# A change to a kernel

A Trainium2 kernel in raw Bass. Each change is traced through the code before it is run; then its result is given, and at the end why.

## The inputs

From the reference program:

~~~python
D_MODEL = 1024
BATCH = 1
SEQ = 128
DEPTH = 2
DEC_BATCH = 1
DEC_SEQ = 256
PAST_LEN = 128
GRID_W = 64
EPS = 1e-6
NEG_BIG = -1e30
ATTN_QBLK = 128
A_HEADS = 4
A_DIM = 32
ROPE_BASE = 10000.0
B_HEADS = 4
B_DK = 64
B_DV = 64
B_CHUNK = 32
C_HEADS = 4
C_DIM = 64
NA_WIN_H = 8
NA_WIN_W = 16
NA_QW = 16
NA_KW = NA_QW + NA_WIN_W
D_GROUPS = 4
D_GROUP_DIM = 64
A_W = A_HEADS * 2 * A_DIM
B_KW = B_HEADS * B_DK
B_VW = B_HEADS * B_DV
C_W = C_HEADS * C_DIM
D_W = D_GROUPS * D_GROUP_DIM
MIX_W = A_W + B_VW + C_W + D_W
PROJ_SPLITS = (A_W, A_W, A_W, B_KW, B_KW, B_KW, B_VW, B_VW, C_W, C_W, C_W, D_W)
PROJ_W = 3 * A_W + 3 * B_KW + 2 * B_VW + 3 * C_W + D_W
N_EXPERTS = 16
N_GROUPS = 4
TOP_K = 2
D_EXPERT = 512
kernel_name = "hybrid_dit_prefix_step"
_drawn_inputs = setup_inputs
def setup_inputs(seed: int = 0) -> dict:
    key = jax.random.key(seed)
    ks = jax.random.split(key, 26)
    f32 = jnp.float32
    nrm = lambda k, shape, s: jax.random.normal(k, shape, f32) * s
    return {
        "x_prompt": nrm(ks[0], (BATCH, SEQ, D_MODEL), 1.0),
        "x_sample": nrm(ks[1], (DEC_BATCH, DEC_SEQ, D_MODEL), 1.0),
        "cache_diff_k": nrm(ks[2], (DEC_BATCH, DEPTH, A_HEADS, PAST_LEN, 2 * A_DIM), 1.0),
        "cache_diff_v": nrm(ks[3], (DEC_BATCH, DEPTH, A_HEADS, PAST_LEN, 2 * A_DIM), 1.0),
        "cache_na_k": nrm(ks[4], (DEC_BATCH, DEPTH, C_HEADS, PAST_LEN, C_DIM), 1.0),
        "cache_na_v": nrm(ks[5], (DEC_BATCH, DEPTH, C_HEADS, PAST_LEN, C_DIM), 1.0),
        "state_hgrn": nrm(ks[6], (DEC_BATCH, DEPTH, 2, B_HEADS, B_DK, B_DV), 0.5),
        "c": nrm(ks[7], (DEC_BATCH, D_MODEL), 1.0),
        "c_ctx": nrm(ks[8], (D_MODEL,), 1.0),
        "norm1_g": 1.0 + nrm(ks[9], (DEPTH, D_MODEL), 0.05),
        "norm2_g": 1.0 + nrm(ks[10], (DEPTH, D_MODEL), 0.05),
        "ada_w": nrm(ks[11], (DEPTH, D_MODEL, 6 * D_MODEL), 0.5 * D_MODEL ** -0.5),
        "ada_b": nrm(ks[12], (DEPTH, 6 * D_MODEL), 0.02),
        "w_in": nrm(ks[13], (DEPTH, D_MODEL, PROJ_W), D_MODEL ** -0.5),
        "w_out": nrm(ks[14], (DEPTH, MIX_W, D_MODEL), MIX_W ** -0.5),
        "diff_lambda": nrm(ks[15], (DEPTH, 4, A_DIM), 0.1),
        "diff_subln_g": 1.0 + nrm(ks[16], (DEPTH, 2 * A_DIM), 0.05),
        "hgrn_lb_logits": nrm(ks[17], (DEPTH, 2, B_KW), 0.5),
        "hgrn_norm_g": 1.0 + nrm(ks[18], (DEPTH, B_DV), 0.05),
        "na_rpb": nrm(ks[19], (DEPTH, C_HEADS, 2 * NA_WIN_H - 1, 2 * NA_WIN_W - 1), 0.5),
        "router_w": nrm(ks[20], (D_MODEL, N_EXPERTS), D_MODEL ** -0.5),
        "router_b": nrm(ks[21], (N_EXPERTS,), 0.01),
        "moe_w_gate": nrm(ks[22], (DEPTH, N_EXPERTS, D_MODEL, D_EXPERT), D_MODEL ** -0.5),
        "moe_w_up": nrm(ks[23], (DEPTH, N_EXPERTS, D_MODEL, D_EXPERT), D_MODEL ** -0.5),
        "moe_w_down": nrm(ks[24], (DEPTH, N_EXPERTS, D_EXPERT, D_MODEL), D_EXPERT ** -0.5),
        "final_norm_g": 1.0 + nrm(ks[25], (D_MODEL,), 0.05),
    }
def setup_inputs(seed=0):
    import zlib
    import numpy as np
    out = dict(_drawn_inputs(seed))
    spreads = {}
    factors = {'state_hgrn': 8.0, 'hgrn_norm_g': 4.049}
    for name, (base, spread) in spreads.items():
        noise = np.random.default_rng([zlib.crc32(name.encode()), seed]).standard_normal(out[name].shape)
        drawn = base * np.exp(spread * noise) if base else spread * noise
        out[name] = __import__('jax').numpy.asarray(drawn.astype(out[name].dtype))
    for name, factor in factors.items():
        out[name] = (out[name] * factor).astype(out[name].dtype)
    return out
~~~

## The kernel

This version passes the check below. Parts that the changes do not touch are left out, as marked.

~~~python
import math
from contextlib import ExitStack
import numpy as np
import concourse.bass as bass
from concourse import mybir
F32 = mybir.dt.float32
U32 = mybir.dt.uint32
ALU = mybir.AluOpType
ACT = mybir.ActivationFunctionType
AX = mybir.AxisListType.X
P = 128
D = 1024
KC = D // P
L = 2
NT = 3
T = NT * P
H = 4
HP = 2
GRID_W = 64
# ... lines 20 to 24 left out
SLOTS = 4
BLK = 4096
LEVELS = [64, 32, 16, 8, 4, 2, 1]
NLEV = len(LEVELS)
# ... lines 29 to 31 left out
RPB_H, RPB_W = 15, 31
RPER = 2 * GRID_W - 1
ADA_FIRST = [0, 1, 2, 3]
# ... lines 35 to 43 left out
PRE = [[("ada", 0, j) for j in ADA_FIRST if l == 0] + [("win", l, j) for j in WIN_ORDER]
       + [("ada", m, j) for m, j in BETWEEN[l]] + [("wout", l, j) for j in range(2)] for l in range(L)]
# ... lines 46 to 49 left out
ATT = ([("A", 0, h) for h in range(H)] + [("C", 0, h) for h in range(H)]
       + [(m, t, h) for m in "AC" for t in (1, 2) for h in range(H)])
# ... lines 52 to 57 left out
def filler_jobs(l, at):
    n = filler(l, at)
# ... lines 60 to 63 left out
def filler(l, at):
    kind, i = at
# ... lines 66 to 69 left out
def pipelined(blocks):
    jobs = []
    for n, (l, j) in enumerate(blocks):
        jobs += [("row", l, j)] + ([("mod", *blocks[n - 1])] if n else [])
    return jobs + [("mod", *blocks[-1])]
def b_jobs(l, n):
    u, h2 = n // 2, n % 2
    jobs = [("kd", l, u)] if h2 == 0 else []
    jobs += [("gram", l, u, h2, g) for g in range(4)] + ([("kv", l, u)] if h2 == 0 else [])
    return jobs + filler_jobs(l, ("B", n))
def layer_jobs(l):
    jobs = pipelined([(0, j) for j in ADA_FIRST]) if l == 0 else []
    jobs += [("hT", 2 * l, k) for k in range(KC)]
    jobs += [("bq", l, 0), ("bq", l, 1)] + [("av", l, t) for t in range(NT)]
    jobs += [("z", l, d, hp) for d in range(2) for hp in range(HP)]
    jobs += [("bvg", l, t) for t in range(NT)] + [("aqk", l, t) for t in range(NT)]
    jobs += b_jobs(l, 0) + b_jobs(l, 1) + [("cq", l, hp) for hp in range(HP)]
    jobs += b_jobs(l, 2) + b_jobs(l, 3) + [("ck", l, hp) for hp in range(HP)] + b_jobs(l, 4) + b_jobs(l, 5)
    jobs += [("cvdu", l, 0), ("cvdu", l, 1)] + b_jobs(l, 6) + b_jobs(l, 7) + [("cvdu", l, 2)]
    jobs += [("du", l, c, w) for c in range(2) for w in range(2)] + [("dy", l, c) for c in range(2)]
    jobs += [("cc", l), ("nk", l)]
    for n in range(NSLOT_PROJ, BSLOTS):
        jobs += b_jobs(l, n)
    jobs += [("bo", l, t, h2) for t in range(NT) for h2 in range(2)]
    jobs += [("aT", l, w, hp) for w in range(2) for hp in range(HP)]
    for i in range(len(ATT) + 3):
        if i < len(ATT):
            jobs += [("sc", l, i, m) for m in range(2 if ATT[i][0] == "A" else 1)]
        if 0 <= i - 2 < len(ATT):
            jobs += [("pT", l, i - 2)]
        if i >= 3:
# ... lines 101 to 107 stand in the diff
    return jobs
def place_jobs():
    place, n, uses = {}, 0, [0] * BANKS
    for l in range(L):
# ... lines 112 to 120 left out
def hybrid_step(nc, x_prompt, x_sample, cache_diff_k, cache_diff_v, cache_na_k, cache_na_v, state_hgrn, ada_w, ada_b,
                w_in, w_out, diff_lambda, diff_subln_g, hgrn_norm_g, router_w, router_b, moe_w_gate, moe_w_up,
                moe_w_down, final_norm_g, params, rpb_pad, consts, masks, slots0, outs):
    y_prompt, y_sample, new_diff_k, new_diff_v, new_na_k, new_na_v, new_state = outs
    place = place_jobs()
    with ExitStack() as ctx:
        def sb(name, shape, dt=F32):
            return ctx.enter_context(nc.sbuf_tensor(name, shape, dt))
        def sem(name):
            return ctx.enter_context(nc.semaphore(name))
        ring = sb("ring", [P, SLOTS, BLK])
        x = sb("x", [P, NT, D])
        hT = sb("hT", [P, KC, T])
        gate = sb("gate", [P, 2, D])
        big = sb("big", [P, 7168])
# ... lines 136 to 141 left out
        bias = sb("bias", [P, H, 2, 4, GRID_W])
        cachek = sb("cachek", [P, 4, H, 64])
# ... lines 144 to 150 left out
        gsub = sb("gsub", [P, 2, L, 64])
# ... lines 152 to 161 left out
        def carve(buf, at, *shape):
            names = "abcde"[:len(shape)]
            v = buf[:, at:at + int(np.prod(shape))]
            if len(shape) == 1:
                return v
            return v.rearrange(f"p ({' '.join(names)}) -> p {' '.join(names)}", **dict(zip(names, shape)))
        def strided(v, offset, *dims):
            return bass.AP(v.tensor, v.offset + offset, [list(v.ap[0])] + [list(d) for d in dims])
        tok = carve(big, 0, NT, PTOK)
        cqT = carve(big, NT * PTOK, HP, T)
        ckT = carve(big, NT * PTOK + HP * T, HP, 4 * P)
        xn = carve(big, 0, NT, D)
        htok = carve(big, 0, NT, D)
        ybuf = carve(big, NT * D, 2, D)
# ... lines 176 to 182 stand in the diff
        aqT = carve(bbuf, 0, HP, T)
        akT = carve(bbuf, HP * T, HP, 4 * P)
        oA = carve(bbuf, HP * T + HP * 4 * P, NT * H, 64)
        oC = carve(bbuf, HP * T + HP * 4 * P + NT * H * 64, NT * H, 64)
# ... lines 187 to 194 left out
        oB = carve(dbuf, 10 * T, NT * H, 64)
        squares = carve(mprod[:, :, :].rearrange("p a b -> p (a b)"), 0, NT * H, 64)
        xg = carve(dbuf, 0, 2, D)
        hTg = carve(dbuf, 2 * D, KC, P)
        zTg = carve(dbuf, 2 * D + KC * P, FC, P)
        mflat = mprod[:, :, :].rearrange("p a b -> p (a b)")
        diag = carve(mflat, 0, 2, 4, P)
        rows = gate[:, 0, :].rearrange("p (b n) -> p b n", b=2)
        lamt = carve(mflat, 0, L, 4, 32)
        Ud = carve(hT[:, :, :].rearrange("p a b -> p (a b)"), 0, 2, 768)
        nkout = carve(rtmp, 0, H, 64)
# ... lines 206 to 216 left out
        namask = cst(GRID_W)
# ... lines 218 to 225 left out
        par_lb = carve(par, 2 * L * KC + 48 * L, L, 4)
# ... lines 227 to 235 left out
        lbt, omlb = tmp(L, 4), tmp(L, 4)
        lam = tmp(L)
# ... lines 238 to 244 left out
        lbe = tmp(L, 4)
        lbm = tmp(4)
        lm2 = tmp(L, 2)
        lme = tmp(L, 2)
# ... lines 249 to 264 left out
        full = [sem(f"bank{b}_filled") for b in range(BANKS)]
        free = [sem(f"bank{b}_read_out") for b in range(BANKS)]
        landed = [sem(f"slot{s}_landed") for s in range(SLOTS)]
        d_x, d_const, d_par, d_row, d_out = (sem(n) for n in ("x_landed", "consts_landed", "params_landed", "rows_landed", "outputs_stored"))
# ... lines 269 to 275 stand in the diff
        sync_passed, pool_passed = sem("sync_passed"), sem("pool_passed")
        ov = [{k: sem(f"ov{l}_{k}") for k in ("weights_landed", "tensor", "vector", "scalar", "list_landed", "gathered", "stored")} for l in range(L)]
        table = nc.dram_tensor("slot_table", (NE * T, 4), U32, kind="Internal").ap()
        hrow = nc.dram_tensor("hidden_rows", (T, D), F32, kind="Internal").ap()
        yrow = nc.dram_tensor("expert_rows", (2 * T, D), F32, kind="Internal").ap()
        skew = nc.dram_tensor("skew_rows", (L * H * RPB_H, GRID_W, RPER), F32, kind="Internal").ap()
        d_cache, d_state, d_bias, d_fin = (sem(n) for n in ("cache_landed", "state_landed", "bias_landed", "final_gain_landed"))
        ch_dve, ch_act, ch_pool = (sem(n) for n in ("vector_step", "scalar_step", "pool_step"))
        s_expc, s_sc, s_lbl, s_lbe = (sem(n) for n in ("exp_c_ready", "silu_c_ready", "init_exponents_ready", "init_exps_ready"))
        s_ss, s_ms, s_ln, s_xn = (sem(n) for n in ("sumsq_ready", "meansq_ready", "rstd_guess_ready", "xnorm_ready"))
        s_mod, s_e, s_f, s_lf = (sem(n) for n in ("modulation_ready", "exp_z_ready", "forget_ready", "log_forget_ready"))
        s_q, s_diff, s_dec, s_X, s_att = (sem(n) for n in ("q_ready", "exponents_ready", "decays_ready", "operands_ready", "b_scores_ready"))
        s_rope, s_bias, s_mx, s_pr, s_w = (sem(n) for n in ("rope_done", "bias_masked", "neg_max_ready", "c_latent_probs_ready", "weights_ready"))
        s_pss, s_pln, s_post = (sem(n) for n in ("sub_meansq_ready", "sub_rstd_guess_ready", "subnorm_ready"))
        s_diag, s_sq, s_rstd = sem("gate_diagonals_ready"), sem("head_squares_ready"), sem("head_rstd_ready")
        s_x, s_rl, s_re, s_gates, s_y = (sem(n) for n in ("residual_done", "logits_ready", "router_exp_ready", "gates_ready", "result_ready"))
# ... lines 292 to 299 left out
        def ready(eng, job, i=0):
            b, nth = bank(job, i)
            eng.wait_ge(full[b], nth)
            return ps[:, b, :]
# ... lines 304 to 306 left out
        def release(eng, ins, job, i=0):
# ... lines 308 to 311 left out
        for l in range(L):
# ... lines 313 to 316 left out
            for j in range(2):
                last_job[("wout", l, j)] = ("wo", l, j, NT - 1)
        EXPERT_LAST = ["a", "u", "dn1"]
        def exponents(eng, step, l, u):
            t, hp = UNITS[u]
            c2, out = C2[:, hp, t, :], dec[u % 2]
            for n, m in enumerate(LEVELS):
# ... lines 324 to 326 left out
                step(eng.tensor_tensor(strided(out, n * 2 * P + m, [P, 2], [M, nb], [1, m]), right, ref, ALU.subtract))
                step(eng.tensor_tensor(strided(out, n * 2 * P, [P, 2], [M, nb], [1, m]), ref, left, ALU.subtract))
            at = NLEV * 2 * P
            step(eng.tensor_copy(out[:, at:at + P], c2[:, 1:129]))
            step(eng.tensor_copy(out[:, at + 3 * P:at + 4 * P], c2[:, 129:257]))
            step(eng.tensor_scalar(out[:, at + P:at + 2 * P], c2[:, 129:257], -1.0, c2[:, 257:258], ALU.mult, ALU.add))
            step(eng.tensor_scalar(out[:, at + 2 * P:at + 3 * P], c2[:, 1:129], -1.0, c2[:, 128:129], ALU.mult, ALU.add))
            eng.tensor_copy(out[:, at + 4 * P:at + 4 * P + 2], strided(c2, 128, [129, 2])).then_inc(s_diff, 1)
            eng.wait_ge(s_diff, l * len(UNITS) + u + 1)
        def gate_of(e):
            at = slice(e, e + 1) if isinstance(e, int) else bass.ds(e, 1)
# ... lines 338 to 347 left out
        def _(sp):
            sp.dma_start(par[:, :], params).then_inc(d_par, 16)
            for l in range(L):
                for i_n, (kind, m, j) in enumerate(PRE[l]):
# ... lines 352 to 357 left out
                    if kind == "ada":
                        src = ada_w[m, :, j * 512:(j + 1) * 512]
                    elif kind == "win":
                        src = w_in[l, :, j * 512:(j + 1) * 512]
                    else:
                        src = w_out[l, :, j * 512:(j + 1) * 512]
                    sp.dma_start(ring[:, n % SLOTS, :].rearrange("p (k n) -> p k n", k=KC),
                                 src.rearrange("(k p) n -> p k n", p=P)).then_inc(landed[n % SLOTS], 16)
# ... lines 366 to 368 left out
                def expert_block(e, i, q, first):
                    slot = (len(PRE[l]) + q) % SLOTS
                    if first and q < SLOTS:
                        ready(sp, last_job[PRE[l][len(PRE[l]) - SLOTS + q]])
                    else:
                        back = q - SLOTS
                        ready(sp, (EXPERT_LAST[back % 3], l), i * EXP_PER_BODY + back // 3)
                        if not first:
                            sp.wait_ge(d_par, 16)
                    src = (gview, uview, dview)[q % 3][e]
                    dst = ring[:, slot, :].rearrange("p (k n) -> p k n", k=(KC, KC, FC)[q % 3])
                    sp.dma_start(dst, src).then_inc(landed[slot], 16)
# ... lines 381 to 386 left out
                ready(sp, ("dn1", l), NE - 1)
                sp.wait_ge(s_ovt, l + 1)
                n_ov = sp.value_load(ovt[0:1, 0:1], min_val=0, max_val=MAXOV)
                with sp.If(n_ov > 0):
                    with sp.Fori(0, n_ov) as r:
                        e = sp.value_load(ovt[0:1, bass.ds(r + 1, 1)], min_val=0, max_val=NE - 1)
# ... lines 393 to 403 left out
        def _(pool):
            n_pool = [0]
            def step(ins):
                n_pool[0] += 1
                ins.then_inc(ch_pool, 1)
                pool.wait_ge(ch_pool, n_pool[0])
            pool.dma_start(const[:, :], consts).then_inc(d_const, 16)
            pool.dma_start(mflat[:, 0:L * 128], diff_lambda.rearrange('l a d -> (l a d)').partition_broadcast(P)).then_inc(d_row, 16)
            pool.dma_start(gsub[:, 0, :, :], diff_subln_g.partition_broadcast(P)).then_inc(d_row, 16)
            pool.dma_start(gsub[:, 1, :, :], hgrn_norm_g.partition_broadcast(P)).then_inc(d_row, 16)
            pool.dma_start(mk[:, :, :], masks.rearrange("p (g n) -> p g n", g=GRAM)).then_inc(d_tabs, 16)
# ... lines 415 to 421 stand in the diff
                for n, src in enumerate((cache_diff_k, cache_diff_v, cache_na_k, cache_na_v)):
                    pool.dma_start(cachek[:, n, :, :], src[0, l].rearrange("h p d -> p h d")).then_inc(d_cache, 16)
                for hp in range(HP):
# ... lines 425 to 441 stand in the diff
                    pool.wait_ge(d_st, 16 * HP * 2 * l)
                    pool.wait_ge(d_out, 16 * 4 * l)
                qk = tok[:, 1:3, 0:512]
                for t in range(2):
# ... lines 446 to 448 left out
                    sn = ropes[:, t, :].unsqueeze(1).broadcast_to([P, 16, 16])
                    step(pool.tensor_tensor(rr[:, :, :, 0], pr[:, :, :, 1], sn, ALU.mult))
                    step(pool.tensor_tensor(rr[:, :, :, 1], pr[:, :, :, 0], sn, ALU.mult))
                    step(pool.tensor_tensor(v, v, ropec[:, t, :].unsqueeze(1).broadcast_to([P, 16, 32]), ALU.mult))
                    step(pool.tensor_tensor(pr[:, :, :, 0], pr[:, :, :, 0], rr[:, :, :, 0], ALU.subtract))
                    step(pool.tensor_tensor(pr[:, :, :, 1], pr[:, :, :, 1], rr[:, :, :, 1], ALU.add))
                pool.engine_nop().then_inc(s_rope, 1)
                def later_exponents(u):
                    ready(pool, ("gram", l, u - 2, 1, 3))
# ... lines 458 to 463 stand in the diff
                                   tok[:, 0, c0:c0 + 256].rearrange("p (h d) -> p h d", h=H)).then_inc(d_out, 16)
                moved(pool, ("nk", l))
                pool.dma_start(new_na_k[0, l].rearrange("h p d -> p h d"), nkout).then_inc(d_out, 16)
                moved(pool, ("kv", l, 0))
# ... lines 468 to 472 left out
                for n, o_ in enumerate((oB, oA)):
# ... lines 474 to 483 left out
                    step(pool.tensor_tensor(o_, o_, rs[:, r0:r0 + 12].unsqueeze(2).broadcast_to([P, 12, 64]), ALU.mult))
                    ins = pool.tensor_tensor(o_, o_, gsub[:, 1 - n, l, :].unsqueeze(1).broadcast_to([P, 12, 64]), ALU.mult)
# ... lines 486 to 490 left out
                pool.dma_start(table.rearrange("(p r) w -> p (r w)", p=P), slots0[:, 0:4 * NE * NT]).then_inc(d_tab, 16)
                pool.wait_ge(d_tab, 16 * (l + 1))
                pool.wait_ge(s_pay, l + 1)
                for t in range(NT):
                    for k in range(2):
                        pool.indirect_dma_start(table, bass.IndirectOffsetOnAxis(slotu[:, t, k:k + 1], 0), pay[:, t, k, :],
                                                None).then_inc(d_slot, 16)
                pool.wait_ge(d_slot, 16 * 2 * NT * (l + 1))
                pool.dma_start(lst[:, :, :], table.rearrange("(e s) w -> s e w", e=NE)[0:CAP]).then_inc(d_lst, 16)
                pool.wait_ge(d_lst, 16 * (l + 1))
                pool.wait_ge(d_hrow, 16 * (l + 1))
                def gather(e):
                    pool.indirect_dma_start(xg[:, e % 2, :], None, hrow, bass.IndirectOffsetOnAxis(lst[:, e, 0:1], 0)).then_inc(d_g[e % 2], 16)
                gather(0)
                gather(1)
                for e in range(NE + 1):
                    if e + 2 < NE:
                        ready(pool, ("xt1", l), e)
                        gather(e + 2)
                    if e:
                        moved(pool, ("dn0", l), e - 1)
                        moved(pool, ("dn1", l), e - 1)
                        pool.indirect_dma_start(yrow, bass.IndirectOffsetOnAxis(lst[:, e - 1, 1:2], 0), ybuf[:, (e - 1) % 2, :], None,
# ... lines 514 to 517 left out
                with pool.If(n_ov > 0):
                    for b in range(2):
                        pool.wait_ge(d_sc[b], 16 * (NE // 2) * (l + 1))
                    with pool.Fori(0, n_ov) as r:
                        row = pool.value_load(ovt[0:1, bass.ds(r + (1 + MAXOV), 1)], min_val=0, max_val=(NE - 1) * T + 2 * CAP)
                        pool.dma_start(lsto[:, :], table[bass.ds(row, CAP)]).then_inc(o_["list_landed"], 16)
                        pool.wait_ge(o_["list_landed"], 16 * r + 16)
                        pool.sem_inc(pool_passed, 1)
                        pool.indirect_dma_start(xg[:, 0, :], None, hrow, bass.IndirectOffsetOnAxis(lsto[:, 0:1], 0)).then_inc(o_["gathered"], 16)
                        pool.wait_ge(o_["vector"], 4 * r + 4)
                        pool.sem_inc(pool_passed, 1)
                        pool.indirect_dma_start(yrow, bass.IndirectOffsetOnAxis(lsto[:, 1:2], 0), ybuf[:, 0, :], None,
                                                bounds_check=2 * T - 1, oob_is_err=False).then_inc(o_["stored"], 16)
                        pool.wait_ge(o_["stored"], 16 * r + 16)
                        pool.sem_inc(pool_passed, 1)
# ... lines 533 to 540 stand in the diff
        def _(act):
            n_act = [0]
            def step(ins):
                n_act[0] += 1
                ins.then_inc(ch_act, 1)
                act.wait_ge(ch_act, n_act[0])
            def rstd_guess(a, b, s_in, n_in, s_done):
                act.wait_ge(s_in, n_in)
# ... lines 549 to 559 stand in the diff
                    else:
                        ins.then_inc(s_ss, 1)
                rstd_guess(0, NT, s_ms, n + 1, s_ln)
            def gate_copy(l, which):
                for s in range(2):
                    for b in range(2):
                        p = ready(act, ("gbc", l, which, s, b))
                        release(act, act.activation(gate[:, s, b * 512:(b + 1) * 512], p, ACT.Copy), ("gbc", l, which, s, b))
            def row_copy(blocks, n):
                if n >= 2:
                    ready(act, ("mod", *blocks[n - 2]))
                copy_out(rows[:, n % 2, :], ("row", *blocks[n]), 512)
            def modulate(l, which):
                act.wait_ge(s_mod, 2 * l + which + 1)
                for k in range(1, KC, 2):
                    job = ("hT", 2 * l + which, k)
                    p = ready(act, job)
                    for s, (a, b) in enumerate(((0, P), (P, T))):
                        ins = act.activation(hT[:, k, a:b], p[:, a:b], ACT.Identity, scale=A1[:, which, k, s:s + 1],
                                             bias=modv[:, l, 3 * KC * which + k, s:s + 1])
# ... lines 580 to 582 left out
            def copy_out(dst, job, cols=None, src=None):
                p = ready(act, job)
                release(act, act.activation(dst, p[:, 0:cols] if src is None else src(p), ACT.Copy), job)
            act.dma_start(x[:, 0, :], x_prompt[0]).then_inc(d_x, 16)
# ... lines 587 to 602 stand in the diff
                for t in range(NT):
                    copy_out(tok[:, t, AV:AV + 256], ("av", l, t), 256)
                for d in range(2):
                    for hp in range(HP):
                        moved(act, ("z", l, d, hp))
                act.activation(E, Z, ACT.Exp, scale=-1.0).then_inc(s_e, 1)
                for t in range(NT):
                    p = ready(act, ("bvg", l, t))
# ... lines 611 to 614 left out
                def decays(u):
                    act.wait_ge(s_diff, l * len(UNITS) + u + 1)
                    act.activation(dec[u % 2], dec[u % 2], ACT.Exp).then_inc(s_dec, 1)
                def fill_in(at):
                    n = filler(l, at)
# ... lines 620 to 636 left out
                for hp in range(HP):
                    p = ready(act, ("ck", l, hp))
# ... lines 639 to 652 left out
                copy_out(ckT[:, :, P:2 * P], ("cc", l), src=lambda p: p[:, 0:256].rearrange("p (a b) -> p a b", a=HP))
# ... lines 654 to 660 left out
                for t in range(NT):
                    for h2 in range(2):
                        copy_out(oB[:, t * H + h2:(t + 1) * H:2, :], ("bo", l, t, h2),
                                 src=lambda p: p[:, 0:P].rearrange("p (a b) -> p a b", a=HP))
# ... lines 665 to 668 left out
                for i in range(len(ATT) + 3):
                    if i < len(ATT):
# ... lines 671 to 678 left out
                        else:
                            scale = 32 ** -0.5 if m == "A" else 64 ** -0.5
                            for mp in range(2 if m == "A" else 1):
                                p = ready(act, ("sc", l, i, mp))
                                release(act, act.activation(prob[:, i % 2, mp, 0:nk], p[:, 0:nk], ACT.Exp, scale=scale,
                                                            bias=nmx[:, i % 2, mp:mp + 1],
# ... lines 685 to 711 left out
                act.dma_start(hrow.rearrange("(t p) d -> p t d", p=P), htok).then_inc(d_hrow, 16)
                act.wait_ge(s_rl, l + 1)
                act.activation(score, logit, ACT.Exp, scale=-1.0).then_inc(s_re, 1)
                act.wait_ge(d_lst, 16 * (l + 1))
# ... lines 716 to 746 left out
        def _(dve):
            n_dve = [0]
            def step(ins):
                n_dve[0] += 1
                ins.then_inc(ch_dve, 1)
                dve.wait_ge(ch_dve, n_dve[0])
# ... lines 753 to 758 left out
            def normalize(n):
                dve.wait_ge(s_ss, n + 1)
                dve.tensor_scalar(ms[:, 0:NT], ss[:, 0:NT], 1.0 / D, EPS, ALU.mult, ALU.add).then_inc(s_ms, 1)
# ... lines 762 to 783 left out
            def scales(l, which):
# ... lines 785 to 788 left out
                dve.tensor_tensor(a, a, g[:, l, :].unsqueeze(2).broadcast_to([P, KC, 2]), ALU.mult).then_inc(s_mod, 1)
# ... lines 790 to 800 left out
            def operands(l, u):
# ... lines 802 to 810 left out
                at = NLEV * 2 * P
                if t:
                    step(dve.tensor_tensor(qdec[:, t - 1, hp, :, :], strided(d_, at, [P, 2], [1, P]),
                                           q0.unsqueeze(1).broadcast_to([P, 2, P]), ALU.mult))
                kk = strided(d_, at + 2 * P, [P, 2], [1, P])
                step(dve.tensor_tensor(kk, kk, strided(k0, 0, [HP * T, 2], [1, P]), ALU.mult))
                step(dve.tensor_copy(gdec[:, u, :], d_[:, at + 4 * P:at + 4 * P + 2]))
                dve.tensor_tensor(d_[:, at:at + P], k0, kT[:, 1, hp, t * P:(t + 1) * P], ALU.add).then_inc(s_X, 1)
                dve.wait_ge(s_X, l * len(UNITS) + u + 1)
            def masked_scores(l, u, h2):
                dst = attT[:, 2 * u + h2, :]
                for half in range(2):
                    for g in (2 * half, 2 * half + 1):
                        n = min(4, GRAM - 4 * g)
                        p = ready(dve, ("gram", l, u, h2, g))
# ... lines 826 to 830 left out
                    if half == 0:
                        step(dve.tensor_reduce(dst, red, AX, ALU.add))
                    else:
                        step(dve.tensor_reduce(mprod[:, 7, :], red, AX, ALU.add))
                dve.tensor_tensor(dst, dst, mprod[:, 7, :], ALU.add).then_inc(s_att, 1)
                dve.wait_ge(s_att, (l * len(UNITS) + u) * 2 + h2 + 1)
            def states(l, u):
                t, hp = UNITS[u]
                job = ("kv", l, u)
                p = ready(dve, job)
# ... lines 841 to 854 left out
                release(dve, ins, job)
            step(dve.memset(scp[:, :, :], 0.0))
            dve.wait_ge(s_expc, 1)
            step(dve.tensor_scalar(e1, e1, 1.0, None, ALU.add))
# ... lines 859 to 882 stand in the diff
                    for j in ADA_FIRST:
# ... lines 884 to 889 stand in the diff
                        release(dve, dve.tensor_scalar(Z[:, d, hp, :], p[:, 0:T], -80.0, None, ALU.max), ("z", l, d, hp))
                dve.wait_ge(s_e, l + 1)
                step(dve.tensor_scalar(Z, E, 1.0, None, ALU.add))
                step(dve.reciprocal(Z, Z))
                for d in range(2):
                    for hp in range(HP):
                        w = 2 * d + hp
                        step(dve.tensor_scalar(F[:, d, hp, :], Z[:, d, hp, :], omlb[:, l, w:w + 1], lbt[:, l, w:w + 1], ALU.mult, ALU.add))
                        step(dve.scalar_tensor_tensor(out=kT[:, d, hp, :], in0=E[:, d, hp, :], scalar=omlb[:, l, w:w + 1],
# ... lines 899 to 907 left out
                def fill_in(at):
                    n = filler(l, at)
# ... lines 910 to 925 left out
                for i in range(len(ATT) + 3):
                    if i < len(ATT):
                        m, t, h = ATT[i]
                        nk = T if t else P
                        if m == "C" and t:
# ... lines 931 to 933 left out
                            p = ready(dve, job)
                            step(dve.tensor_scalar(scb[:, i % 2, 0:P], p[:, 0:P], 64 ** -0.5, None, ALU.mult))
                            dve.wait_ge(s_bias, l + 1)
                            release(dve, dve.scalar_tensor_tensor(
                                out=scb[:, i % 2, P:T], in0=p[:, P:T], scalar=64 ** -0.5,
                                in1=bias[:, h, t - 1, :, :].rearrange("p a b -> p (a b)"), op0=ALU.mult, op1=ALU.add), job)
                            step(dve.tensor_reduce(mx[:, i % 2, 0:1], scb[:, i % 2, :], AX, ALU.max))
                            dve.tensor_scalar(nmx[:, i % 2, 0:1], mx[:, i % 2, 0:1], -1.0, None, ALU.mult).then_inc(s_mx, 1)
                        else:
                            nm = 2 if m == "A" else 1
                            scale = 32 ** -0.5 if m == "A" else 64 ** -0.5
                            for mp in range(nm):
                                p = ready(dve, ("sc", l, i, mp))
                                step(dve.tensor_reduce(mx[:, i % 2, mp:mp + 1], p[:, 0:nk], AX, ALU.max))
                            dve.tensor_scalar(nmx[:, i % 2, 0:nm], mx[:, i % 2, 0:nm], -scale, None, ALU.mult).then_inc(s_mx, 1)
                    if 1 <= i <= len(ATT):
# ... lines 950 to 957 left out
                        if m == "A":
                            step(dve.reciprocal(rsum[:, j % 4, :], sums[:, j % 2, :]))
                            step(dve.tensor_scalar(rneg[:, j % 2, :], sums[:, j % 2, 0:1], rsum[:, j % 4, 1:2], lam[:, l:l + 1], ALU.mult, ALU.mult))
                            if j >= 2:
                                ready(dve, ("pT", l, j - 2))
                            dve.scalar_tensor_tensor(out=wmix[:, j % 2, 0:nk], in0=prob[:, j % 2, 1, 0:nk], scalar=rneg[:, j % 2, :],
                                                     in1=prob[:, j % 2, 0, 0:nk], op0=ALU.mult, op1=ALU.add).then_inc(s_w, 1)
                        else:
                            dve.reciprocal(rsum[:, j % 4, 0:1], sums[:, j % 2, 0:1]).then_inc(s_w, 1)
                        dve.wait_ge(s_w, l * len(ATT) + j + 1)
                    fill_in(("AC", i))
                    for n, (at_, c0) in enumerate(((NORM_B, 12), (NORM_A, 0))):
                        if i == at_:
                            dve.wait_ge(s_sq, 2 * l + n + 1)
                            step(dve.tensor_reduce(ss[:, c0:c0 + 12], squares, AX, ALU.add))
# ... lines 973 to 978 left out
                for c in range(0, 6, 2):
                    p = ready(dve, ("mT", l, c))
                    release(dve, dve.tensor_copy(hT[:, c, :], p[:, 0:T]), ("mT", l, c))
                gate_diagonals(l, 0)
# ... lines 983 to 999 stand in the diff
                normalize(2 * l + 1)
                modulate(l, 1)
                for t in range(NT):
                    p = ready(dve, ("hb", l, t, 0))
                    release(dve, dve.tensor_copy(htok[:, t, 0:512], p), ("hb", l, t, 0))
                p = ready(dve, ("rt", l))
# ... lines 1006 to 1009 left out
                step(dve.reciprocal(score, score))
                step(dve.tensor_tensor(selv, score, rbias[:, :].unsqueeze(1).broadcast_to([P, NT, NE]), ALU.add))
                sg = selv.rearrange("p t (g e) -> p (t g) e", e=4)
                rankb = rank.unsqueeze(1).broadcast_to([P, NT * 4, 4])
                def first_max(one_hot, values, best, n):
                    rb = rank.unsqueeze(1).broadcast_to([P, n, 4])
                    step(dve.tensor_reduce(best, values, AX, ALU.max))
                    step(dve.tensor_tensor(eqv[:, 0:n, :], values, best.unsqueeze(2).broadcast_to([P, n, 4]), ALU.is_equal))
                    step(dve.tensor_tensor(eqv[:, 0:n, :], eqv[:, 0:n, :], rb, ALU.mult))
                    step(dve.tensor_reduce(gsel[:, 0:n], eqv[:, 0:n, :], AX, ALU.max))
                    step(dve.tensor_tensor(one_hot, eqv[:, 0:n, :], gsel[:, 0:n].unsqueeze(2).broadcast_to([P, n, 4]), ALU.is_equal))
# ... lines 1021 to 1026 left out
                for oh in (oh1, oh2):
                    v = oh.rearrange("p (t g) e -> p t g e", g=4)
                    step(dve.tensor_tensor(v, v, g4.unsqueeze(3).broadcast_to([P, NT, 4, 4]), ALU.mult))
# ... lines 1030 to 1033 left out
                step(dve.tensor_reduce(den, gates, AX, ALU.add))
                step(dve.reciprocal(den, den))
                step(dve.tensor_tensor(gates, gates, den.unsqueeze(2).broadcast_to([P, NT, NE]), ALU.mult))
                p = ready(dve, ("pos", l))
                step(dve.tensor_tensor(posn, p[:, 0:NT * NE].rearrange("p (t e) -> p t e", t=NT),
                                       erow.unsqueeze(1).broadcast_to([P, NT, NE]), ALU.add))
# ... lines 1040 to 1042 left out
                for k in range(2):
                    step(dve.tensor_tensor(tmp3, picks[k], posn, ALU.mult))
                    step(dve.tensor_reduce(slotf[:, :, k:k + 1], tmp3, AX, ALU.add))
                    step(dve.tensor_tensor(tmp3, picks[k], gates, ALU.mult))
                    step(dve.tensor_reduce(payf[:, :, k, 2:3], tmp3, AX, ALU.add))
# ... lines 1048 to 1052 left out
                step(dve.tensor_tensor(pexc, pin, novv, ALU.subtract))
                rb = ridx.unsqueeze(2).broadcast_to([P, MAXOV, NE])
                def over_experts(v):
                    return v.unsqueeze(1).broadcast_to([P, MAXOV, NE])
# ... lines 1057 to 1060 left out
                step(dve.tensor_reduce(oeid, mat2, AX, ALU.add))
                step(dve.tensor_tensor(mat2, rb, over_experts(pexc), ALU.subtract))
# ... lines 1063 to 1065 left out
                step(dve.tensor_reduce(orow, mat2, AX, ALU.add))
# ... lines 1067 to 1071 left out
                dve.wait_ge(d_lst, 16 * (l + 1))
                def expert(i, es, first=False, last=False):
                    e = i * EXP_PER_BODY + es
                    if not last:
                        p = ready(dve, ("xt0", l), e)
                        release(dve, dve.tensor_copy(hTg[:, 0:4, :].rearrange("p a b -> p (a b)"), p), ("xt0", l), e)
                    if not first:
                        p = ready(dve, ("dn1", l), e - 1)
                        stored(dve, l, i, es - 1)
                        release(dve, dve.tensor_scalar(ybuf[:, (es - 1) % 2, 512:1024], p, gate_of(e - 1), None, ALU.mult), ("dn1", l), e - 1)
                    if not last:
                        p = ready(dve, ("u", l), e)
# ... lines 1084 to 1103 left out
                        dve.wait_ge(o_["tensor"], 4 * r + 3)
                        sub(dve.tensor_copy(zTg.rearrange("p a b -> p (a b)"), ps[:, 4, :]), 3)
                        dve.wait_ge(o_["tensor"], 4 * r + 4)
                        sub(dve.tensor_scalar(ybuf[:, 0, :], ps[:, 5:7, :].rearrange("p a b -> p (a b)"), lsto[:, 2:3].bitcast(F32), None, ALU.mult), 4)
# ... lines 1108 to 1119 stand in the diff
        @block.tensor
        def _(pe):
            def slot(l, kind, j):
                n = BLOCK_NO[(kind, l, j)]
                pe.wait_ge(landed[n % SLOTS], 16 * (n // SLOTS + 1))
                return ring[:, n % SLOTS, :].rearrange("p (k n) -> p k n", k=KC)
# ... lines 1126 to 1131 left out
            def mod_rows(l, j):
                w, job = slot(l, "ada", j), ("row", l, j)
# ... lines 1134 to 1162 left out
            def by_token(l, w, job, t, c0, c1):
                p = begin(pe, job)
                fill(matmuls(p[:, 0:c1 - c0], [(hT[:, k, t * P:(t + 1) * P], w[:, k, c0:c1]) for k in range(KC)]), job)
# ... lines 1166 to 1169 left out
            for l in range(L):
                if l == 0:
                    for n, j in enumerate(ADA_FIRST):
                        mod_rows(0, j)
                        if n == 0:
                            pe.wait_ge(d_const, 16)
# ... lines 1176 to 1185 left out
                def b_products(n):
                    u, h2 = n // 2, n % 2
                    t, hp = UNITS[u]
                    d_, at = dec[u % 2], NLEV * 2 * P
# ... lines 1190 to 1298 left out
                for i in range(len(ATT) + 3):
# ... lines 1300 to 1315 left out
                    if 0 <= i - 2 < len(ATT):
                        m, t, h = ATT[i - 2]
                        pe.wait_ge(s_w, l * len(ATT) + i - 1)
                        src = wmix[:, i % 2, :] if m == "A" else prob[:, i % 2, 0, :]
                        transposes(("pT", l, i - 2), [src[:, n * P:(n + 1) * P] for n in range(3 if t else 1)])
# ... lines 1321 to 1335 left out
                for c in range(6):
                    src = (oA, oB, oC)[c // 2].rearrange("p (t h) c -> p t (h c)", t=NT)
                    transposes(("mT", l, c), [src[:, t, (c % 2) * P:(c % 2 + 1) * P] for t in range(NT)])
                for c in range(6):
                    moved(pe, ("mT", l, c))
# ... lines 1341 to 1350 stand in the diff
                    for b in range(2):
                        transposes(("hb", l, t, b), [hT[:, k, t * P:(t + 1) * P] for k in range(4 * b, 4 * b + 4)])
                job = ("rt", l)
                p = begin(pe, job)
                pe.wait_ge(d_row, 16 * 5)
# ... lines 1356 to 1504 left out
~~~

## The check

Each version is built for the chip and then run in the instruction-level simulator with its race detector on. The run must end, and the outputs must be finite and agree with the reference within bounds. A version can fail by a data race, a semaphore race, a deadlock, NaN or inf, wrong values, a read of memory that it has not written, or a refusal by the build. The simulator fills memory that was never written with NaN and refuses most reads of bytes that still belong to an earlier tile.

## Change 1, to the kernel above

~~~diff
--- before.py
+++ after.py
@@ -101,7 +101,7 @@
             jobs += [("ao", l, i - 3)]
         jobs += filler_jobs(l, ("AC", i))
     jobs += [("mT", l, c) for c in range(6)] + [("gbc", l, 0, s, b) for s in range(2) for b in range(2)]
-    jobs += [("wo", l, b, t) for b in range(2) for t in range(NT)]
+    jobs += [("wo", l, b, t) for t in range(NT) for b in range(2)]
     jobs += [("gbc", l, 1, s, b) for s in range(2) for b in range(2)]
     jobs += [("hT", 2 * l + 1, k) for k in range(KC)] + [("hb", l, t, b) for t in range(NT) for b in range(2)]
     jobs += [("rt", l), ("pos", l)]
@@ -176,7 +176,7 @@
         sS = carve(big, NT * D + 2 * D, FE)
         zb = carve(big, NT * D + 2 * D + FE, FE)
         yr = carve(big, 0, NT, 2, D)
-        junk = carve(big, NT * D, D)
+        junk = carve(big, 2 * NT * D, D)
         qT = carve(bbuf, 0, HP, T)
         kT = carve(bbuf, HP * T, 2, HP, T)
         C2 = carve(bbuf, 3 * HP * T, HP, NT, 258)
@@ -269,7 +269,8 @@
         d_st, d_y = sem("scan_states_stored"), sem("y_stored")
         d_tabs = sem("masks_and_records_landed")
         d_skew = sem("skew_rows_written")
-        d_tab, d_hrow, d_slot, d_lst, d_yr = (sem(n) for n in ("table_cleared", "hidden_rows_stored", "slots_scattered", "slot_lists_landed", "expert_rows_landed"))
+        d_tab, d_hrow, d_slot, d_lst = (sem(n) for n in ("table_cleared", "hidden_rows_stored", "slots_scattered", "slot_lists_landed"))
+        d_yr = [sem(f"expert_rows_landed{t}") for t in range(NT)]
         d_g = [sem(f"gathered{i}") for i in range(2)]
         d_sc = [sem(f"expert_rows_stored{i}") for i in range(2)]
         s_sel, s_pay, s_ovt = (sem(n) for n in ("choices_ready", "slots_ready", "overflow_table_ready"))
@@ -415,7 +416,6 @@
             pool.dma_start(pay[:, :, :, :], slots0[:, 4 * NE * NT:].rearrange("p (t k w) -> p t k w", t=NT, k=2)).then_inc(d_tabs, 16)
             pool.dma_start(wrt[:, :, :], router_w.rearrange("(k p) n -> p k n", p=P)).then_inc(d_row, 16)
             pool.dma_start(rbias[:, :], router_b.partition_broadcast(P)).then_inc(d_row, 16)
-            pool.dma_start(skew, rpb_pad.unsqueeze(1).broadcast_to([L * H * RPB_H, GRID_W, RPER])).then_inc(d_skew, 16)
             for l in range(L):
                 if l:
                     moved(pool, ("ao", l - 1, len(ATT) - 1))
@@ -425,17 +425,8 @@
                     for d in range(2):
                         pool.dma_start(S0[:, hp, d, :], state_hgrn[0, l, d, 2 * hp:2 * hp + 2].rearrange("h k v -> (h k) v")).then_inc(d_state, 16)
                 if l == 0:
-                    pool.wait_ge(d_skew, 16)
-                for h in range(H):
-                    for qt in range(2):
-                        for r2 in range(2):
-                            at = ((l * H + h) * RPB_H + 7 - 2 * qt - r2) * GRID_W * RPER + GRID_W - 1
-                            src = bass.AP(skew.tensor, skew.offset + at, [[RPER - 1, GRID_W], [GRID_W * RPER, 4], [1, GRID_W]])
-                            pool.dma_start(bias[64 * r2:64 * r2 + 64, h, qt, :, :], src).then_inc(d_bias, 16)
-                pool.wait_ge(d_const, 16)
-                pool.wait_ge(d_bias, 256 * (l + 1))
-                bv3 = bias[:, :, :, :, :].rearrange("p h q r c -> p (h q r) c")
-                pool.tensor_tensor(bv3, bv3, namask.unsqueeze(1).broadcast_to([P, 32, GRID_W]), ALU.add).then_inc(s_bias, 1)
+                    ready(pool, ("z", 0, 1, 1))
+                    pool.dma_start(skew, rpb_pad.unsqueeze(1).broadcast_to([L * H * RPB_H, GRID_W, RPER])).then_inc(d_skew, 16)
                 for t in range(NT):
                     moved(pool, ("aqk", l, t))
                 if l:
@@ -458,6 +449,18 @@
                     exponents(pool, step, l, u)
                 for u in range(2, len(UNITS)):
                     later_exponents(u)
+                if l == 0:
+                    pool.wait_ge(d_skew, 16)
+                for h in range(H):
+                    for qt in range(2):
+                        for r2 in range(2):
+                            at = ((l * H + h) * RPB_H + 7 - 2 * qt - r2) * GRID_W * RPER + GRID_W - 1
+                            src = bass.AP(skew.tensor, skew.offset + at, [[RPER - 1, GRID_W], [GRID_W * RPER, 4], [1, GRID_W]])
+                            pool.dma_start(bias[64 * r2:64 * r2 + 64, h, qt, :, :], src).then_inc(d_bias, 16)
+                pool.wait_ge(d_const, 16)
+                pool.wait_ge(d_bias, 256 * (l + 1))
+                bv3 = bias[:, :, :, :, :].rearrange("p h q r c -> p (h q r) c")
+                pool.tensor_tensor(bv3, bv3, namask.unsqueeze(1).broadcast_to([P, 32, GRID_W]), ALU.add).then_inc(s_bias, 1)
                 moved(pool, ("cvdu", l, 0))
                 for dst, c0 in ((new_diff_k, AK), (new_diff_v, AV), (new_na_v, CV)):
                     pool.dma_start(dst[0, l].rearrange("h p d -> p h d"),
@@ -533,8 +536,8 @@
                 for b in range(2):
                     pool.wait_ge(d_sc[b], 16 * (NE // 2) * (l + 1))
                 for t in range(NT):
-                    pool.dma_start(yr[:, t, :, :], yrow[2 * t * P:2 * (t + 1) * P].rearrange("(p k) d -> p k d", k=2)).then_inc(d_yr, 16)
-            pool.wait_ge(s_x, 2 * L)
+                    pool.dma_start(yr[:, t, :, :], yrow[2 * t * P:2 * (t + 1) * P].rearrange("(p k) d -> p k d", k=2)).then_inc(d_yr[t], 16)
+            pool.wait_ge(s_x, NT * 2 * L)
             pool.dma_start(gate[:, 0, :], final_norm_g.partition_broadcast(P)).then_inc(d_fin, 16)
             pool.wait_ge(d_st, 16 * HP * 2 * L)
         @block.scalar
@@ -549,11 +552,11 @@
                 step(act.activation(lnv[:, a:b], ms[:, a:b], ACT.Ln))
                 act.activation(rs[:, a:b], lnv[:, a:b], ACT.Exp, scale=-0.5).then_inc(s_done, 1)
             def sum_squares(n):
-                if n:
-                    act.wait_ge(s_x, n)
-                else:
-                    act.wait_ge(d_x, 32)
-                for t in range(NT):
+                for t in range(NT):
+                    if n:
+                        act.wait_ge(s_x, NT * (n - 1) + t + 1)
+                    elif t == 0:
+                        act.wait_ge(d_x, 32)
                     ins = act.activation(junk, x[:, t, :], ACT.Square, accum_out=ss[:, t:t + 1])
                     if t < NT - 1:
                         step(ins)
@@ -587,16 +590,16 @@
             act.dma_start(x[:, 1:3, :], x_sample[0].rearrange("(t p) d -> p t d", p=P)).then_inc(d_x, 16)
             act.wait_ge(d_par, 16)
             act.activation(e1, par_c, ACT.Exp, scale=-1.0).then_inc(s_expc, 1)
-            act.wait_ge(s_lbl, 1)
-            act.activation(lbe, lbe, ACT.Exp).then_inc(s_lbe, 1)
-            act.activation(lme, lm2, ACT.Exp).then_inc(s_lbe, 1)
-            c_lat = 0
             for l in range(L):
                 sum_squares(2 * l)
                 if l == 0:
                     for n in range(len(ADA_FIRST)):
                         row_copy([(0, j) for j in ADA_FIRST], n)
                 modulate(l, 0)
+                if l == 0:
+                    act.wait_ge(s_lbl, 1)
+                    act.activation(lbe, lbe, ACT.Exp).then_inc(s_lbe, 1)
+                    act.activation(lme, lm2, ACT.Exp).then_inc(s_lbe, 1)
                 for hp in range(HP):
                     p = ready(act, ("bq", l, hp))
                     release(act, act.activation(qT[:, hp, :], p[:, 0:T], ACT.Silu), ("bq", l, hp))
@@ -859,24 +862,7 @@
             step(dve.reciprocal(e1, e1))
             dve.wait_ge(d_par, 16)
             dve.tensor_tensor(scp[:, :, 0:2], par_c, e1, ALU.mult).then_inc(s_sc, 1)
-            dve.wait_ge(d_row, 16 * 5)
             dve.wait_ge(d_const, 16)
-            step(dve.tensor_tensor(lbm, par_lb[:, 0, :], par_lb[:, 1, :], ALU.max))
-            step(dve.tensor_tensor(lbe, par_lb, lbm.unsqueeze(1).broadcast_to([P, L, 4]), ALU.subtract))
-            step(dve.tensor_tensor(lamt[:, :, 0::2, :], lamt[:, :, 0::2, :], lamt[:, :, 1::2, :], ALU.mult))
-            dve.tensor_reduce(lm2, lamt[:, :, 0::2, :], AX, ALU.add).then_inc(s_lbl, 1)
-            dve.wait_ge(s_lbe, 2)
-            step(dve.tensor_tensor(lbm, lbe[:, 0, :], lbe[:, 1, :], ALU.add))
-            step(dve.reciprocal(lbm, lbm))
-            step(dve.tensor_tensor(lbe, lbe, lbm.unsqueeze(1).broadcast_to([P, L, 4]), ALU.mult))
-            step(dve.tensor_tensor(lbt[:, 0, :], lbe[:, 0, :], lbe[:, 0, :], ALU.subtract))
-            step(dve.tensor_tensor(lbt[:, 1, :], lbt[:, 0, :], lbe[:, 1, :], ALU.add))
-            step(dve.tensor_scalar(omlb, lbt, -1.0, 1.0, ALU.mult, ALU.add))
-            for l in range(L):
-                lam_init = 0.8 - 0.6 * math.exp(-0.3 * l)
-                step(dve.tensor_tensor(lam[:, l:l + 1], lme[:, l, 1:2], lme[:, l, 0:1], ALU.subtract))
-                step(dve.tensor_scalar(lam[:, l:l + 1], lam[:, l:l + 1], -lam_init, None, ALU.add))
-                step(dve.tensor_scalar(gsub[:, 0, l, :], gsub[:, 0, l, :], 1.0 - lam_init, None, ALU.mult))
             for l in range(L):
                 normalize(2 * l)
                 if l == 0:
@@ -884,6 +870,24 @@
                         modulation(0, j)
                 scales(l, 0)
                 modulate(l, 0)
+                if l == 0:
+                    dve.wait_ge(d_row, 16 * 5)
+                    step(dve.tensor_tensor(lbm, par_lb[:, 0, :], par_lb[:, 1, :], ALU.max))
+                    step(dve.tensor_tensor(lbe, par_lb, lbm.unsqueeze(1).broadcast_to([P, L, 4]), ALU.subtract))
+                    step(dve.tensor_tensor(lamt[:, :, 0::2, :], lamt[:, :, 0::2, :], lamt[:, :, 1::2, :], ALU.mult))
+                    dve.tensor_reduce(lm2, lamt[:, :, 0::2, :], AX, ALU.add).then_inc(s_lbl, 1)
+                    dve.wait_ge(s_lbe, 2)
+                    step(dve.tensor_tensor(lbm, lbe[:, 0, :], lbe[:, 1, :], ALU.add))
+                    step(dve.reciprocal(lbm, lbm))
+                    step(dve.tensor_tensor(lbe, lbe, lbm.unsqueeze(1).broadcast_to([P, L, 4]), ALU.mult))
+                    step(dve.tensor_tensor(lbt[:, 0, :], lbe[:, 0, :], lbe[:, 0, :], ALU.subtract))
+                    step(dve.tensor_tensor(lbt[:, 1, :], lbt[:, 0, :], lbe[:, 1, :], ALU.add))
+                    step(dve.tensor_scalar(omlb, lbt, -1.0, 1.0, ALU.mult, ALU.add))
+                    for m in range(L):
+                        lam_init = 0.8 - 0.6 * math.exp(-0.3 * m)
+                        step(dve.tensor_tensor(lam[:, m:m + 1], lme[:, m, 1:2], lme[:, m, 0:1], ALU.subtract))
+                        step(dve.tensor_scalar(lam[:, m:m + 1], lam[:, m:m + 1], -lam_init, None, ALU.add))
+                        step(dve.tensor_scalar(gsub[:, 0, m, :], gsub[:, 0, m, :], 1.0 - lam_init, None, ALU.mult))
                 for d in range(2):
                     for hp in range(HP):
                         p = ready(dve, ("z", l, d, hp))
@@ -983,17 +987,17 @@
                 for s in range(2):
                     for b in range(2):
                         moved(dve, ("gbc", l, 0, s, b))
-                for b in range(2):
-                    for t in range(NT):
+                for t in range(NT):
+                    for b in range(2):
                         job = ("wo", l, b, t)
                         p = ready(dve, job)
                         release(dve, dve.tensor_tensor(mflat[:, 0:512], p, gate[:, min(t, 1), b * 512:(b + 1) * 512], ALU.mult), job)
                         xs = x[:, t, b * 512:(b + 1) * 512]
                         ins = dve.tensor_tensor(xs, xs, mflat[:, 0:512], ALU.add)
-                        if (b, t) != (1, NT - 1):
+                        if b == 0:
                             step(ins)
-                ins.then_inc(s_x, 1)
-                dve.wait_ge(s_x, 2 * l + 1)
+                    ins.then_inc(s_x, 1)
+                    dve.wait_ge(s_x, NT * 2 * l + t + 1)
                 gate_diagonals(l, 1)
                 scales(l, 1)
                 dve.wait_ge(d_out, 16 * 4 * (l + 1))
@@ -1108,12 +1112,13 @@
                 for s in range(2):
                     for b in range(2):
                         moved(dve, ("gbc", l, 1, s, b))
-                dve.wait_ge(d_yr, 16 * NT * (l + 1))
-                step(dve.tensor_tensor(yr[:, :, 0, :], yr[:, :, 0, :], yr[:, :, 1, :], ALU.add))
-                step(dve.tensor_tensor(yr[:, 0, 0, :], yr[:, 0, 0, :], gate[:, 0, :], ALU.mult))
-                step(dve.tensor_tensor(yr[:, 1:3, 0, :], yr[:, 1:3, 0, :], gate[:, 1, :].unsqueeze(1).broadcast_to([P, 2, D]), ALU.mult))
-                dve.tensor_tensor(x[:, :, :], x[:, :, :], yr[:, :, 0, :], ALU.add).then_inc(s_x, 1)
-                dve.wait_ge(s_x, 2 * l + 2)
+                for t in range(NT):
+                    dve.wait_ge(d_yr[t], 16 * (l + 1))
+                    y = yr[:, t, 0, :]
+                    step(dve.tensor_tensor(y, y, yr[:, t, 1, :], ALU.add))
+                    step(dve.tensor_tensor(y, y, gate[:, min(t, 1), :], ALU.mult))
+                    dve.tensor_tensor(x[:, t, :], x[:, t, :], y, ALU.add).then_inc(s_x, 1)
+                    dve.wait_ge(s_x, NT * (2 * l + 1) + t + 1)
             normalize(2 * L)
             dve.wait_ge(d_fin, 16)
             dve.tensor_tensor(xn, xn, gate[:, 0, :].unsqueeze(1).broadcast_to([P, NT, D]), ALU.mult).then_inc(s_y, 1)
@@ -1341,10 +1346,9 @@
                 for c in range(2):
                     moved(pe, ("dy", l, c))
                 gate_spread(l, 0)
-                for b in range(2):
-                    w = slot(l, "wout", b)
-                    for t in range(NT):
-                        by_token(l, w, ("wo", l, b, t), t, 0, 512)
+                for t in range(NT):
+                    for b in range(2):
+                        by_token(l, slot(l, "wout", b), ("wo", l, b, t), t, 0, 512)
                 gate_spread(l, 1)
                 hidden(2 * l + 1)
                 for t in range(NT):
~~~

### Trace

1. Hunks in order.
 - (a) `wo` jobs become t-outer, b-inner; this touches PSUM bank placement.
 - (b) `junk` moves from column 3072 to 6144 of `big`.
 - (c) `d_yr` becomes three semaphores.
 - (d) The `skew` DMA leaves the Pool preamble.
 - (e) It is reissued in layer 0 behind `ready(pool, ("z", 0, 1, 1))`, and the `bias` loads leave that place.
 - (f) The `bias` loads and mask add move behind `later_exponents`.
 - (g) Per-tile `d_yr[t]` increments, and Pool's final `s_x` wait becomes `NT * 2 * L`.
 - (h) `sum_squares` waits per tile.
 - (i) ScalarE's `lbe`/`lme` exponentials move behind `modulate(0, 0)`; `c_lat = 0` disappears.
 - (j), (k) VectorE's lower-bound and lambda block moves behind `modulate(0, 0)`, with index `m`.
 - (l) VectorE's `wo` loop is reordered, with one `s_x` per tile.
 - (m) The expert-row sum is done per tile.
 - (n) TensorE's `wo` loop is reordered.

2. `wo` order (a, l, n). The list gives (b,t) = (0,0),(1,0),(0,1),(1,1),(0,2),(1,2). TensorE fills in `for t ... for b`, and VectorE drains in the same order with `job = ("wo", l, b, t)`. Job list, producer and consumer agree, so no bank waits on a job behind it. Lines 112 to 120 of the placement are left out, but the list is what changed.

3. Are ring slots released too early? `last_job[("wout", l, j)] = ("wo", l, j, NT - 1)`. Block 0's last use is now the fifth job, (0,2), and block 1's is the sixth, (1,2); both are still that block's last reader. The expert refill waits on that job's `full`. TensorE's repeated `slot` waits for block 0 all come before that job, so no later DMA can satisfy them. Both blocks must be resident at t=0: they end `PRE[l]` and use adjacent slots of four, and the load of `wout 1` waits on an older block, not on `wout 0`. No cycle.

4. `s_x` counts. Layer 0 `wo`: values 1, 2, 3 (`NT*2*l+t+1`). Layer 0 expert sum: 4, 5, 6 (`NT*(2*l+1)+t+1`). Layer 1: 7..9 and 10..12. `sum_squares(n)` waits `NT*(n-1)+t+1`: n=1 gives 1..3, n=2 gives 4..6, n=3 gives 7..9, n=4 gives 10..12. Pool waits for 12. VectorE is the only incrementer shown, and it waits on each value before the next, so no wait can be met by other increments. Any use in an omitted line cannot be checked.

5. VectorE scratch in the `wo` loop. `mflat[:, 0:512]` is rewritten per job. For b=0 the add is stepped; for b=1 `s_x` is incremented and waited on. Both precede the next `mflat` write. The write-to-read pair within one job goes through `release`, unchanged. `gate_diagonals(l, 1)`, which reuses `mflat`, comes after the t=2 wait.

6. Does `junk` overlap something live? 6144+1024 = 7168, exactly the width of `big`. `yr` covers 0 to 6144, so squares of tile 0 no longer touch `yr` tiles 1 and 2, which VectorE or DMA may still be using; the old 3072 to 4096 would have. `ckT` is 1024 wide; its start depends on `PTOK`, in an omitted line, but must be at or below 6144, and it may overlap `junk`. `sum_squares(2l+1)` starts only after `wo` tile 0, which TensorE does after all `sc` and `mT` jobs, so `ckT` readers are finished. `tok` is another matter: output DMAs read `tok[:, 0, ...]`, the first `PTOK` columns, well below 6144. `zb` begins at 5120+`FE`; its readers precede the expert outputs that feed `d_yr[t]` and then `s_x`. At layer 1, `ckT` writes come after `sum_squares(2)`, whose last square feeds `s_ss` and the `normalize` path. Closed.

7. Early squares and small columns. ScalarE writes `ss[:, 0:1]` after s_x=1. VectorE's head-norm reads of `ss` were earlier in its stream, and attention output had to pass through Pool and TensorE before `wo`. Squares of x tile 0 run beside VectorE's updates of x tiles 1 and 2, disjoint bytes. The three squares share `junk`, and `step(ins)` separates them.

8. Expert rows (c, g, m). Each layer gives each `d_yr[t]` one +16, and VectorE waits 16 then 32. Layer 1's DMA is issued long after layer 0's wait. The per-tile arithmetic uses gate row 0 for t=0 and row 1 otherwise, matching the earlier form. Operands are [P, D] fp32 in SBUF, each dependent pair stepped. All `d_yr` uses shown are indexed.

9. Does overwriting `gate` race with the later tiles? `gate_copy(l, 1)` needs `gbc` filled by TensorE from diagonals that VectorE writes after the last `wo` wait. Row copies of layer 1 follow `sum_squares(2)`, which waits for 6. The final-gain DMA waits for 12. Closed.

10. Pool moves (d, e, f). `z(0,1,1)` needs nothing that Pool issues afterwards: `consts` and the row loads are issued earlier. `skew` is written once and waited on (`d_skew`, 16) before the `bias` loads read it. Sixteen loads give 256 per layer, matching `256 * (l + 1)`. For layer 1, `moved(pool, ("ao", l - 1, len(ATT) - 1))` still stands before the rewrite of `bias`, after VectorE's C reads.

11. Could the later `bias` deadlock? VectorE needs `s_bias` only in latent C attention. Pool reaches the loads after `later_exponents(5)`, which waits on `gram` of unit 3; those jobs precede attention and never read `bias`. The Pool norm work, which waits on attention, is after the add. No cycle.

12. The removed early `pool.wait_ge(d_const, 16)` stood before the rope steps reading `ropes`/`ropec`; are those still covered? Whether they lie in `const` is in omitted lines. If so, TensorE executes `pe.wait_ge(d_const, 16)` in its first `mod_rows` iteration, before `z`, and Pool then waits on `full` of `z(0,1,1)`. The constants are landed before the rope, by transitive order.

13. Lower bounds (i, j, k). ScalarE and VectorE both reach the exchange after `modulate(0, 0)`. VectorE raises `s_lbl` without needing ScalarE beyond `modulate`; ScalarE then raises `s_lbe` twice, and VectorE waits for 2. Neither waits behind the other's later work. `lbt`/`omlb` are first read in the `F` loop, and `lam` in attention, both later. `gsub[:, 0]` is read by Pool after attention. Loop variable `m` leaves `l` intact.

14. `lamt` lives in `mflat[:, 0:256]` and must now survive `normalize(0)`, `modulation`, `scales` and `modulate`. Apart from the load and the in-place product of `lamt` itself, the writers of `mflat` and `mprod` that the print shows or names (`gate_diagonals`, `masked_scores`, `wo`, squares) all come later; the bodies of `normalize` and `modulation` are partly left out, and nothing printed there names that buffer. The wait on `d_row` for 80 covers all five loads and precedes the first `lamt` read.

15. `c_lat = 0` goes away. No printed line of the ScalarE program reads it; lines 671 to 678, where it could be used, are left out. A use there would stop the build with a Python name error. Nothing printed shows one.

16. Weighing: the counts match, the new orders agree on all engines, and the moved waits are covered. The riskiest new access is `junk` at 6144 during tile-wise `s_x`; `yr = carve(big, 0, NT, 2, D)` ending at 6144 closes it. The residue is `c_lat`, `lamt` and unseen `s_x` uses. The forecast is a pass.

Verdict before the run: it passes the check (chance of passing: 77 in 100).

### Result

The version passed the check.

## Why change 1 passed

A near version failed with a data race:

~~~text
RaceCondition: Single-core race (core 0)
WRITE(big) without proper synchronization with prior op WRITE(big) that updates expert_rows_landed1 to 16, but this WRITE only waited on expert_rows_landed1 >= 0. The prior op is SDMA packets on SWDGE queue 0 (qPoolDynamic) engines 0,1,2,3,4,5,6,7,8,9,10,11,12,13,14,15 (#82 on engine 0).
Prior Instruction I-933 :  PL DMACopy out=[dt.float32@big_set+2048:[[7168, 128], [1, 2048]]] in=[dt.float32@expert_rows_set+262144:[[2048, 128], [1, 2048]]] queue=qPoolDynamic mode=Copy oob_is_err=True cce_op=AluOpType.bypass single_packet=False ant_dge_precooked=False  update:S[expert_rows_landed1]+=16
[cut]
~~~

From that version to this one:

~~~diff
--- before.py
+++ after.py
@@ -177,5 +177,5 @@
         zb = carve(big, NT * D + 2 * D + FE, FE)
         yr = carve(big, 0, NT, 2, D)
-        junk = carve(big, NT * D, D)
+        junk = carve(big, 2 * NT * D, D)
         qT = carve(bbuf, 0, HP, T)
         kT = carve(bbuf, HP * T, 2, HP, T)
~~~

The weak point is the per-tile `sum_squares` after the expert sum. ScalarE now squares tile 0 as soon as `s_x` reaches `NT * (n - 1) + t + 1`, which is 4 for n=2. VectorE raised that after waiting for `d_yr[0]` only. The DMA into `yr` tile 1 may still be running.

By the code, `yr = carve(big, 0, NT, 2, D)` gives tile 1 columns 2048 to 4096, and `yr` ends at 6144. The near version kept `junk = carve(big, NT * D, D)`, columns 3072 to 4096, inside tile 1.

Its message names I-933, the write at `big_set+2048` of 2048 columns that takes `expert_rows_landed1` to 16. The later write had waited only for `expert_rows_landed1 >= 0`. The message as printed does not name that write; only `junk` moved between the two versions, so it is likely the Square of tile 0 with output `junk`.

Here `junk = carve(big, 2 * NT * D, D)` covers 6144 to 7168, the tail of `big`, outside every `yr` tile. That is the only line that differs.

The kernel before the change could keep the old place: VectorE waited for all of `d_yr`, `16 * NT * (l + 1)`, and raised `s_x` once after the whole sum.

The deciding rule, that an overlapping write by an engine has to be ordered behind the earlier DMA's completion, comes from the message; the Trainium skill's DMA page likewise makes the completion semaphore the ordering.

On a chip. No chip run of this version is shown, and a pass in the simulator leaves that open.

The trace in hindsight. The forecast was right. Step 6 decided it. One side claim there is false: "no longer touch `yr` tiles 1 and 2 ... the old 3072 to 4096 would have". Tile 2 covers 4096 to 6144, so the old `junk` overlapped tile 1 only. The new range, 6144 to 7168, is recounted correctly. The `s_x` values in step 4 and the 256 in step 10 also recount.

Step 12 rested on where `ropes` and `ropec` lie, step 15 on lines where `c_lat` might be read, and steps 9 and 14 partly on left-out bodies. The pass settles those doubts for the simulator: no name error, no race on `lamt`, `gate` or the rope tables.

To carry over. When one wait for several DMAs is split into a wait per tile, check every scratch buffer written by the consumer that now starts early against the destination ranges of the tiles still in flight.
